# A change to a kernel

A Trainium2 kernel in Tile. Each change is traced through the code before it is run; then its result is given, and at the end why.

## The inputs

From the reference program:

~~~python
D_MODEL = 1024
BATCH = 1
SEQ = 512
DEPTH = 1
N_HEADS_ATTN = 8
HEAD_DIM = 64
V_DIM = 2 * HEAD_DIM
QK_WIDTH = N_HEADS_ATTN * 2 * HEAD_DIM
ATTN_WIDTH = N_HEADS_ATTN * V_DIM
Q_BLOCK = 128
N_BUCKETS = 32
MAX_DISTANCE = 128
CONV_WIDTH = D_MODEL
CONV_K = 3
IN_SPLITS = (QK_WIDTH, 2 * QK_WIDTH, 2 * QK_WIDTH + ATTN_WIDTH,
             2 * QK_WIDTH + ATTN_WIDTH + CONV_WIDTH,
             2 * QK_WIDTH + ATTN_WIDTH + 2 * CONV_WIDTH,
             2 * QK_WIDTH + ATTN_WIDTH + 3 * CONV_WIDTH,
             2 * QK_WIDTH + ATTN_WIDTH + 3 * CONV_WIDTH + D_MODEL)
IN_COLS = 2 * QK_WIDTH + ATTN_WIDTH + 3 * CONV_WIDTH + 2 * D_MODEL
N_GROUPS = 4
EXPERTS_PER_GROUP = 8
N_EXPERTS = N_GROUPS * EXPERTS_PER_GROUP
TOP_K_IN_GROUP = 2
D_EXPERT = 512
EXPERT_BLOCK = 128
LN_EPS = 1e-5
DN_ALPHA = (2 * DEPTH) ** 0.25
DN_BETA = (8 * DEPTH) ** -0.25
kernel_name = "hybrid_diffattn_shortconv_hmoe_deepnorm"
_drawn_inputs = setup_inputs
def setup_inputs(seed: int = 0) -> dict:
    key = jax.random.key(seed)
    ks = jax.random.split(key, 24)
    def nrm(k, shape, scale):
        return jax.random.normal(k, shape, jnp.float32) * scale
    L, D = DEPTH, D_MODEL
    return {
        "x": nrm(ks[0], (BATCH, SEQ, D), 1.0),
        "ln0_g": 1.0 + nrm(ks[1], (D,), 0.02),
        "ln0_b": nrm(ks[2], (D,), 0.02),
        "rel_table": nrm(ks[3], (N_BUCKETS, N_HEADS_ATTN), 0.5),
        "w_in": nrm(ks[4], (L, D, IN_COLS), D ** -0.5),
        "gate_b": nrm(ks[5], (L, 2, D), 0.1),
        "lam_vecs": nrm(ks[6], (L, 4, HEAD_DIM), 0.1),
        "subln_g": 1.0 + nrm(ks[7], (L, V_DIM), 0.02),
        "w_attn_proj": nrm(ks[8], (L, ATTN_WIDTH, D), ATTN_WIDTH ** -0.5),
        "conv_w": nrm(ks[9], (L, CONV_K, CONV_WIDTH), CONV_K ** -0.5),
        "w_conv_proj": nrm(ks[10], (L, CONV_WIDTH, D), CONV_WIDTH ** -0.5),
        "w_out": nrm(ks[11], (L, D, D), D ** -0.5 * DN_BETA),
        "ln1_g": 1.0 + nrm(ks[12], (L, D), 0.02),
        "ln1_b": nrm(ks[13], (L, D), 0.02),
        "w_rg": nrm(ks[14], (L, D, N_GROUPS), D ** -0.5),
        "b_rg": nrm(ks[15], (L, N_GROUPS), 0.01),
        "w_re": nrm(ks[16], (L, D, N_EXPERTS), D ** -0.5),
        "b_re": nrm(ks[17], (L, N_EXPERTS), 0.01),
        "w1": nrm(ks[18], (L, N_EXPERTS, D, D_EXPERT), D ** -0.5),
        "w3": nrm(ks[19], (L, N_EXPERTS, D, D_EXPERT), D ** -0.5),
        "w2": nrm(ks[20], (L, N_EXPERTS, D_EXPERT, D), D_EXPERT ** -0.5 * DN_BETA),
        "ln2_g": 1.0 + nrm(ks[21], (L, D), 0.02),
        "ln2_b": nrm(ks[22], (L, D), 0.02),
    }
def setup_inputs(seed=0):
    import zlib
    import numpy as np
    out = dict(_drawn_inputs(seed))
    spreads = {}
    factors = {'gate_b': 3.258,
     'subln_g': 8.0,
     'b_rg': 192.974,
     'b_re': 21.298,
     'ln2_g': 20.432,
     'ln2_b': 21.196}
    for name, (base, spread) in spreads.items():
        noise = np.random.default_rng([zlib.crc32(name.encode()), seed]).standard_normal(out[name].shape)
        drawn = base * np.exp(spread * noise) if base else spread * noise
        out[name] = __import__('jax').numpy.asarray(drawn.astype(out[name].dtype))
    for name, factor in factors.items():
        out[name] = (out[name] * factor).astype(out[name].dtype)
    return out
~~~

## The kernel

This version passes the check below. Parts that the changes do not touch are left out, as marked.

~~~python
import math
from contextlib import nullcontext
import concourse.bass as bass
from concourse import mybir
F32 = mybir.dt.float32
F32R = mybir.dt.float32r
F16 = mybir.dt.float16
I32 = mybir.dt.int32
AF = mybir.ActivationFunctionType
ALU = mybir.AluOpType
AX = mybir.AxisListType
PSUM = bass.MemoryType.PSUM
DRAM = bass.MemoryType.DRAM
ENG = mybir.EngineType
P = 128
S = 512
D = 1024
NT = S // P
ND = D // P
# ... lines 20 to 27 left out
NE = 32
DE = 512
UP = 4096.0
def trunk(tc, a, out, dbg=None):
    nc = tc.nc
    V, A, T, G, SY = nc.vector, nc.scalar, nc.tensor, nc.gpsimd, nc.sync
# ... lines 34 to 50 left out
    def rsqrt(pool, v, n, tag, by=1.0):
# ... lines 52 to 54 left out
        first = A.activation(y[:], y[:], AF.Exp, scale=-0.5)
# ... lines 56 to 58 left out
        return y, first
# ... lines 60 to 96 left out
    def parts_of(parts):
        return (slice(0, 4), slice(4, 8)) if parts is chunks[0] else (slice(0, 8),)
# ... lines 99 to 115 left out
    for p2 in range(3):
        stream += [f"Q{2 * p2}", f"C{2 * p2}", f"V{p2 + 1}", f"Q{2 * p2 + 1}", f"C{2 * p2 + 1}", f"B{p2}"]
# ... lines 118 to 143 left out
    ps = open_pool("ps", bufs=2, space=PSUM)
# ... lines 145 to 160 left out
        V.tensor_scalar(ve, ve, EPS, None, op0=ALU.add)
# ... lines 162 to 210 left out
    with tc.manual_schedule(engines={ENG.DVE, ENG.Activation, ENG.PE}):
# ... lines 212 to 280 left out
        V.tensor_reduce(ls, lp, axis=AX.X, op=ALU.add)
# ... lines 282 to 321 left out
    def values(p2):
        if p2 == 0:
# ... lines 324 to 361 left out
        V.tensor_tensor(kl[lo], pk[lo], k0[lo].bitcast(F32), op=ALU.subtract)
        V.tensor_tensor(kl[hi], pk[hi], k1[hi].bitcast(F32), op=ALU.subtract)
        return (q0, k0, 0), (q1, k1, 64), kl
    def attention(h, v, qk, when=(4, 9)):
# ... lines 366 to 428 left out
        first, apart = when
        for i in range(NT):
            at = first + apart * i
# ... lines 432 to 434 left out
        later(first + 3 * apart + 24, normed)
# ... lines 436 to 460 left out
    vs, ys = {}, {}
    with tc.manual_schedule(engines={ENG.PE}):
        for what in stream:
# ... lines 464 to 468 left out
            elif what[0] == "C":
                ys[n] = conv(n, conv_in(chunk()))
            else:
                gate(n, ys)
# ... lines 473 to 506 left out
    ps = open_pool("psB", bufs=2, space=PSUM, reuse_waits="tile")
# ... lines 508 to 547 left out
    order = [8 * (2 * b + i) + k for k in range(8) for b in range(2) for i in range(2)]
    wsrc = []
    for e in order:
        if e == order[-2]:
            wsrc.append(None)
        v1, v3 = (a[n][0, e].rearrange("(p j) f -> p j f", p=P) for n in ("w1", "w3"))
        v2 = a["w2"][0, e].rearrange("(j p) d -> p j d", p=P)
# ... lines 555 to 558 left out
        for hf in range(2):
# ... lines 560 to 570 left out
    def load_one(k):
        if wsrc[k] is None:
# ... lines 573 to 592 left out
    ps = open_pool("psE", bufs=1, space=PSUM, reuse_waits="tile")
# ... lines 594 to 612 left out
    cmx, mxf = con2.tile([P, 3], I32, name="cmx"), con2.tile([P, 2], F32, name="mxf")
    ghl = con2.tile([P, NT, NE, 2], F32R, name="ghl")
    def router(t, f):
# ... lines 616 to 619 left out
        if f == 1:
            tiles[t]["turn"] = A.copy(hrT[:], pt[:])
# ... lines 622 to 629 left out
    def statistics(t, between=None):
# ... lines 631 to 635 left out
        if between is not None:
# ... lines 637 to 650 left out
        for hf in range(2):
            js = slice(4 * hf, 4 * hf + 4)
            A.copy(upper(t)[:, js, :], hp[:, js, :])
        for hf in range(1 if t == 3 else 2):
# ... lines 655 to 667 left out
        V.tensor_tensor(lt, plg, lt, op=ALU.add)
# ... lines 669 to 718 left out
        V.tensor_tensor(u, u, w, op=ALU.mult)
# ... lines 720 to 746 left out
    def hot16(xT, n):
        return xT[:, 4:6, :].rearrange("p j q -> p (j q)").bitcast(F16)[:, 0:NT * n * 64].rearrange(
            "p (t n q) -> p t n q", t=NT, n=n)
    def gather_part(gt, hf, n, px, t, parts=(0, 1)):
# ... lines 751 to 753 left out
    def gather_turn(xg, m, xT):
        for hf in range(2):
# ... lines 756 to 759 left out
            for jj in range(4):
                j = 4 * hf + jj
                g, b = gbT[:, 0, j:j + 1], gbT[:, 1, j:j + 1]
                if j in (0, 1, 2, 3, 7):
                    last = A.activation(xT[:, j, :m], px[:, jj, :m], AF.Identity, bias=b, scale=g)
                else:
                    turned = V.tensor_scalar(xT[:, j, :m], px[:, jj, :m], g, b, op0=ALU.mult, op1=ALU.add)
        return last, turned
    def project(c, t0, wh, wl, between=(), parts=None):
        parts = parts or ((0, range(ND)),)
        pds = [ps.tile([P, 512], F32, tag="p1", name="pd", bufs=2)[:, 0:256] for _ in {i for i, _ in parts}]
        between = dict(between)
# ... lines 772 to 788 left out
    with tc.manual_schedule(engines={ENG.PE}):
# ... lines 790 to 801 left out
    tiles = [{} for _ in range(NT)]
    px0 = [ps.tile([P, 512], F32, tag="x", name="px", bufs=2) for _ in range(2)]
    prk = ps.tile([P, 512], F32, tag="p2", name="prk")[:, 0:3 * NE].rearrange("p (t e) -> p t e", t=3)
# ... lines 805 to 820 left out
    def listed(t, out=None):
        out = before(t) if out is None else out
# ... lines 823 to 834 left out
    with tc.manual_schedule(engines={ENG.PE, ENG.Activation}):
# ... lines 836 to 848 left out
    with tc.manual_schedule(engines={ENG.PE, ENG.Activation, ENG.DVE, ENG.Pool}):
# ... lines 850 to 862 left out
        pcn = ps.tile([P, 512], F32, tag="p1", name="pcn", bufs=2)[:, 0:NE]
# ... lines 864 to 883 left out
        for hf in range(2):
# ... lines 885 to 905 left out
        first = big.tile([P, 2048], F32, tag="half", name="first")
# ... lines 907 to 958 left out
    ysbr = pE.tile([P, 2, 512], F32R, name="ysbr", bufs=1)
    xgr = pE.tile([P, D], F32, name="xgr", bufs=1)
    selr, xTr = pE.tile([P, S], F32R, name="selr", bufs=1), pE.tile([P, ND, 64], F32, name="xTr", bufs=1)
    sels = [pE.tile([P, S], F32R, name=f"sel{i}", bufs=1) for i in range(2)]
    yss = [[ysb[:, i, h] for h in range(2)] for i in range(2)]
    lhs = selr[0:NE, 0:P]
    ring += ring0
    acc = hres
    slot = cpk[:, 320:321]
    identr = con2.tile([NE, NE], F32R, name="identr")
    V.tensor_copy(identr[:], cpk[:NE, :NE])
    def up(few, xT, s0, w1, w3, tag="p1", p1=None, js=range(ND)):
        if p1 is None:
            p1 = ps.tile([P, DE], F32, tag=tag, name="p1", bufs=2)
        n = 4 if few else 2
        m, wd = P // n, 2 * DE // n
        for j in js:
            for g in range(n):
                c0 = g * wd % DE
                one = T.matmul(p1[m * g:m * g + m, 0:wd], xT[:, j, s0:s0 + m], (w1, w3)[2 * g // n][j][:, c0:c0 + wd],
                               start=j == 0, stop=j == ND - 1)
                if j == js[0] and g == 0:
                    turns["up"] = one
        return p1
    turns = {"n": 0}
    def act(p1, n):
        hh = first[0:64, 1024:1536]
        A.activation(hh[:, :n], p1[0:64, :n], AF.Silu)
        V.tensor_tensor(hh[:, :n], p1[64:128, :n], hh[:, :n], op=ALU.mult)
        return hh
    def turn(hh, n):
        ph = ps.tile([P, 4, 64], F32, tag="h", name="ph")
        turns["n"] += 1
        c0 = 1536 + 256 * (turns["n"] % 2)
        hT = first[:, c0:c0 + 256].rearrange("p (j q) -> p j q", j=4)
        for jj in range(n):
            one = T.transpose(ph[:, jj, :], hh[:, jj * P:(jj + 1) * P], ident[:64, :64])
        turns["ins"] = one, A.copy(hT[:, :n, :], ph[:, :n, :])
        return hT
    def down_products(few, hT, w2, p2, js=range(4), onto=False):
        for j in js:
            for g in range(4 if few else 2):
                if few:
                    o, l = p2[32 * g:32 * g + 32, 0:256], hT[:, j % 2, 32 * (j // 2):32 * (j // 2) + 32]
                    r = w2[j][:, 256 * g:256 * g + 256]
                else:
                    o, l, r = p2[64 * g:64 * g + 64], hT[:, j, :], w2[j][:, 512 * g:512 * g + 512]
                T.matmul(o, l, r, start=j == 0 and not onto, stop=j == 3)
    def down(hT, w2, y0, y1, gc):
        p2 = ps.tile([P, 512], F32, tag="p2", name="p2")
        down_products(False, hT, w2, p2)
        def parts():
            for y, h, l in ((y0, slice(0, 64), slice(64, 128)), (y1, slice(64, 128), slice(0, 64))):
                A.activation(y[h], p2[h], AF.Copy, scale=gc)
                V.scalar_tensor_tensor(y[l], p2[h], gc, y[h].bitcast(F32), op0=ALU.mult, op1=ALU.subtract)
        return parts
    def spread_sel(lhs, slt, sel):
        pb = ps.tile([P, S], F32, tag="c", name="pb", bufs=2)
        T.matmul(pb[:], lhs, rT[:], start=True, stop=True)
        V.tensor_scalar(sel[:], pb[:], slt, None, op0=ALU.is_equal)
    def spread(parts, piece=slice(0, 8)):
        for hf, t in [(i // NT, i % NT) for i in range(8)][piece]:
            pc = ps.tile([P, 512], F32, tag="cx"[t % 2], name="pc", bufs=2)
            for i, (sel, ys) in enumerate(parts):
                T.matmul(pc[:], sel[:, t * P:(t + 1) * P], ys[hf], start=i == 0, stop=i == len(parts) - 1)
            at = acc[:, t, hf * 512:(hf + 1) * 512]
            added = V.tensor_tensor(at, pc[:], at, op=ALU.add)
        return added
    def row_of(e):
        return bc2(identr[:, e:e + 1], [NE, P])
    def bc2(ap, shape):
        return ap.to_broadcast(shape)
    iota2 = con2.tile([P, 64], F32, name="iota2")
    slot2 = con2.tile([P, 1], F32, name="slot2")
    V.tensor_scalar(iota2[:], iota, 64.0, None, op0=ALU.add)
    V.tensor_scalar(slot2[:], slot, 64.0, None, op0=ALU.add)
    def gate_cols(gt, n, gcols, gc):
        pg = ps.tile([P, 4, 64], F32, tag="h", name="pg")
        for t in range(NT):
            T.matmul(pg[:64 * n, 0, 0:2 * n], gt[:, t, :n, :], gcols[:, t, :, :], start=t == 0, stop=t == NT - 1)
        for i in range(n):
            rows_ = slice(64 * i, 64 * i + 64)
            V.tensor_reduce(gc[rows_], pg[rows_, 0, 2 * i:2 * i + 2], axis=AX.X, op=ALU.add)
    def one_hot(place, n):
        return place[:, 0:NT * n * 64].rearrange("p (t n q) -> p t n q", t=NT, n=n)
    xTs = [xT0, first[:, 0:1024].rearrange("p (j q) -> p j q", j=ND)]
    gc0 = pE.tile([P, 1], F32, name="gc0", bufs=1)
    def word(i, engines=(ENG.PE, ENG.DVE, ENG.Activation)):
        return nc.values_load(cnt[0:1, i:i + 1], engines=list(engines), min_val=0, max_val=4 ** 8 - 1)
    with tc.manual_schedule(engines={ENG.PE}), tc.issue_after(loads0.ins):
        words3 = [word(0)]
        for _ in range(2):
            seen = ps.tile([P, DE], F32, tag="p1", name="seen", bufs=2)
            T.matmul(seen[0:1, 0:1], xTs[0][:, 3, 0:1], xTs[0][:, 7, 0:1], start=True, stop=True)
    G.memset(xgr[:], 0.0)
    G.memset(ysbr[:].bitcast(F32), 0.0)
    every = [ENG.PE, ENG.DVE, ENG.Activation, ENG.Pool, ENG.SP]
    ov = out.rearrange("o (t p) d -> p (o t) d", p=P)
    spare_at = [place(6 * NE + 2 + i) for i in range(4)]
    g2 = spare_at[1].rearrange("p (n d) -> p n d", n=2)
    sm, nmu, ve, y, u = (pE.tile([P, NT, 2], F32, name=n, bufs=1) for n in ("sm", "nmu", "ve", "y2", "u2"))
    def hint(label, after=()):
        for i, eng in enumerate((ENG.PE, ENG.DVE, ENG.Activation)):
            with tc.issue_after(after[i].ins) if after else nullcontext():
                tc.mark_branch_hint_location(label, "LikelyTaken", engines=[eng])
    def down_block(hT, w2, ys, gc, b, tag="p2"):
        p2 = ps.tile([P, 512], F32, tag=tag, name="p2", bufs=1 if tag == "p2" else 2)
        down_products(True, hT, w2, p2)
        def parts():
            ps_ = []
            for g in range(4):
                y, h0, l0 = ((ys[0], 0, 64), (ys[1], 64, 0))[g // 2]
                cs = slice(256 * (g % 2), 256 * (g % 2) + 256)
                h0, l0 = h0 + 32 * b, l0 + 32 * b
                ps_.append((p2[32 * g:32 * g + 32, 0:256], y[h0:h0 + 32, cs], y[l0:l0 + 32, cs]))
            lows = []
            for src, h, l in ps_:
                high = A.activation(h, src, AF.Copy, scale=gc).ins
                for low_ in lows:
                    tc.declare_no_dep(high, low_, reason="other rows or columns")
                lows.append(V.scalar_tensor_tensor(l, src, gc, h.bitcast(F32), op0=ALU.mult, op1=ALU.subtract).ins)
        return parts
    def act32(p1, b):
        hh = first[0:64, 1024 + 256 * b:1280 + 256 * b]
        one = A.activation(hh, p1[0:64, 0:256], AF.Silu)
        turns["act"] = V.tensor_tensor(hh, p1[64:128, 0:256], hh, op=ALU.mult), one
        return hh
    def turned_rows(hf, rows, m):
        px = ps.tile([P, 4, P], F32, tag="x", name="px", bufs=2)
        r0 = rows.base_partition()
        x = rows.rearrange("s (p j) -> s j p", j=ND)
        for jj in range(4):
            T.transpose(px[:, jj, :m], x[:, 4 * hf + jj, :], ident[r0:r0 + m, r0:r0 + m])
        return px
    def gained_rows(hf, px, xT, m):
        for jj in range(4):
            j = 4 * hf + jj
            g, b = gbT[:, 0, j:j + 1], gbT[:, 1, j:j + 1]
            if jj < 2:
# ... lines 1098 to 1108 stand in the diff
            r = slice(64 * n + 32 * (b % 2), 64 * n + 32 * (b % 2) + 32)
            return gts[r, 2 * q + b // 2:2 * q + b // 2 + 1] if q or b > 1 else gc0[r]
        def piece(*at):
            if done:
# ... lines 1113 to 1128 stand in the diff
            hT = turn(hh, 2)
            piece(4, 8)
        else:
            if turn_next:
                px0_ = turned_rows(0, xgs[:, (q + 1) % 2, :], P)
            hT = turn(hh, 2)
# ... lines 1135 to 1165 stand in the diff
    mb, f, pos = places_[:, 0], places_[:, 1], places_[:, 2:4]
    ones = cpk[:, 256:257]
    def last_places():
        G.tensor_tensor(mb, rk[:, :, pair_of[0]], rk[:, :, pair_of[1]], op=ALU.add)
        G.tensor_scalar(mb, mb, 0.0, None, op0=ALU.is_gt)
        pB = ps.tile([P, DE], F32, tag="p1", name="pB", bufs=2)[:, 0:4]
        T.matmul(pB, cpk[:, P:2 * P], mb, start=True, stop=False)
        for t in range(1, NT):
            T.matmul(pB[:, t:], ones.to_broadcast([P, P]), mb[:, t - 1:t].to_broadcast([P, NT - t]),
                     start=False, stop=t == NT - 1)
        turned_ = V.tensor_copy(f, pB)
        with tc.issue_after(turned_.ins):
            last2 = cntf[:, pair_of[0]:pair_of[1] + 1:pair_of[1] - pair_of[0]]
# ... lines 1179 to 1185 stand in the diff
        G.tensor_scalar(pos[:, 0], f, n0, 1.0, op0=ALU.add, op1=ALU.add)
        G.tensor_scalar(pos[:, 1], f, n0, -1.0, op0=ALU.add, op1=ALU.mult)
        G.tensor_scalar(pos[:, 1], pos[:, 1], float(S), None, op0=ALU.add)
        for i in range(2):
            G.tensor_tensor(pos[:, i], pos[:, i], mb, op=ALU.mult)
            G.tensor_tensor(pos[:, i], pos[:, i], rk[:, :, pair_of[i]], op=ALU.add)
    hots = first[64:128, 1024:1536].rearrange("p (k q) -> p k q", q=64)
    low, lowt = places_[64:128, 0], places_[64:128, 1]
    def slot_hots(i):
        G.tensor_copy(low, pos[0:64, i])
        for t in range(NT):
            for h, at in enumerate((low, pos[64:128, i])):
                G.tensor_scalar(hots[:, 2 * t + h], iota[64:128], at[:, t:t + 1], None, op0=ALU.is_equal)
    def slot_tokens(i):
        pid = ps.tile([P, DE], F32, tag="p1", name="pid", bufs=2)[0:64, 0:1]
        for t in range(NT):
            for h, tok in enumerate((lowt, cpk[64:128, 376:380])):
                T.matmul(pid, hots[:, 2 * t + h], tok[:, t:t + 1], start=t + h == 0, stop=t + h == NT)
        token = places_[0:64, 0, 0:1]
        A.copy(token, pid)
        for b in range(2):
            for g in range(4):
                G.tensor_scalar(idx_[32 * g:32 * g + 32, i, b:b + 1], token[32 * b:32 * b + 32], 4.0, float(g),
                                op0=ALU.mult, op1=ALU.add)
    in_order = tc.manual_schedule(engines={ENG.PE, ENG.DVE, ENG.Activation})
    in_order.__enter__()
    for m in range(NE - 2):
        if m % 2 == 0:
            fetch(xgr[:], m + 1)
        expert_flow(m)
        load_weights(6 * m + 6 + NRING)
        if m == 1:
            G.memset(xgs[:, 0, :], 0.0)
            fetch_rows(1)
        if m % 2 == 1:
            fetch_rows(m // 2 + 2)
        if m < 3:
            with tc.issue_after(loads0.ins):
                words3.append(word(m + 1))
        if m == 4:
            last_places()
            G.tensor_scalar(lowt, cpk[64:128, 376:380], -64.0, None, op0=ALU.add)
        for i in range(2):
            if m == 8 + 2 * i:
                slot_tokens(i)
        for i in range(2):
# ... lines 1232 to 1239 stand in the diff
    onehots = spare_at[0][:, 0:512].rearrange("p (i t q) -> p i t q", i=2, t=NT)
    gates_ = small_[0:64, 528:532].rearrange("p (i b) -> p i b", i=2)
    avg, own = small_[:, 0:128], small_[:, 512:516]
    gains = spare_at[0][:, 512:1024].rearrange("p (i d) -> p i d", i=2)
    for i in range(2):
        for t in range(NT):
            G.tensor_scalar(onehots[:, i, t, :], iota, pos[:, i, t:t + 1], None, op0=ALU.is_equal)
        for b in range(2):
            for g in range(2):
                r = slice(64 * i + 32 * b, 64 * i + 32 * b + 32)
                G.tensor_copy(gates_[32 * g:32 * g + 32, i, b:b + 1], gts[r, NE - 2:NE - 1])
    G.tensor_scalar(avg.rearrange("p (n q) -> p n q", n=4), bc(iota[:, 0:32].unsqueeze(1), [4, 32]),
                    cpk[:, 321:322], 0.25, op0=ALU.is_equal, op1=ALU.mult)
    G.tensor_scalar(own, iota[:, 0:4], cpk[:, 381:382], 1.0, op0=ALU.subtract, op1=ALU.is_equal)
    G.tensor_scalar(own, own, 4.0, None, op0=ALU.mult)
    def spread_rows(k):
        tag = ("p1", "p2", "h", "p1")[k]
        pg = ps.tile([P, 512], F32, tag=tag, name="pg", bufs=2 if tag == "p1" else 1)
        for i in range(2):
            T.matmul(pg[:], bc2(identr[0:4, k:k + 1], [4, P]), rows2[i], start=i == 0, stop=i == 1)
        A.copy(g2[:, k // 2, k % 2 * 512:k % 2 * 512 + 512], pg[:])
    def gains_of():
        for g in range(4):
            A.copy(gains[32 * g:32 * g + 32], g2[32 * g:32 * g + 32, :, 256 * g:256 * g + 256])
    eps2 = pE.tile([P, 1], F32, name="eps2", bufs=1)
    G.memset(eps2[:], EPS / ALPHA ** 2)
    def squares(t, ssq):
        V.tensor_scalar(nmu[:, t, 0:1], sm[:, t, 0:1], sm[:, t, 1:2], -1.0 / D, op0=ALU.add, op1=ALU.mult)
        A.activation(ssq, acc[:, t, :], AF.Square, bias=nmu[:, t, 0:1], accum_out=ve[:, t, 0:1])
    def rstds(ts):
        vt, yt, ut = (x[:, ts, 0] for x in (ve, y, u))
        A.activation(yt, vt, AF.Ln, scale=1.0 / D, bias=eps2[:])
        A.activation(yt, yt, AF.Exp, scale=-0.5)
        G.tensor_scalar(vt, vt, 1.0 / D, EPS / ALPHA ** 2, op0=ALU.mult, op1=ALU.add)
        G.tensor_tensor(ut, vt, yt, op=ALU.mult)
        G.tensor_tensor(ut, ut, yt, op=ALU.mult)
        G.tensor_scalar(ut, ut, -0.5, 1.5, op0=ALU.mult, op1=ALU.add)
        G.tensor_tensor(yt, ut, yt, op=ALU.mult)
    def summed_half(t, hf, parts):
        pc = ps.tile([P, 512], F32, tag="cx"[hf], name="pc", bufs=2)
        for i, (sel, ys) in enumerate(parts):
            product = T.matmul(pc[:], sel[:, t * P:(t + 1) * P], ys[hf], start=i == 0, stop=i == len(parts) - 1)
        ah = acc[:, t, hf * 512:(hf + 1) * 512]
        added = V.tensor_tensor_reduce(ah, pc[:], ah, 1.0, 0.0, op0=ALU.add, op1=ALU.add, accum_out=sm[:, t, hf:hf + 1])
        return product, added
    class Slots:
        def __init__(self, i, b):
            self.i, self.b, self.s0 = i, b, 64 * i + 32 * b
            self.sel = onehots[:, i, :, 32 * b:32 * b + 32]
            self.gc = gates_[:, i, b:b + 1]
            self.xs = small_[:, 1024 + 512 * i + 256 * b:1280 + 512 * i + 256 * b]
            o = small_[:, 256 + 128 * i + 64 * b:320 + 128 * i + 64 * b]
            self.idx = idx_[:, i, b:b + 1]
            self.st, self.mv, self.sb, self.vs, self.ys, self.us, self.mb = (
                o[:, 8 * k:8 * k + l] for k, l in enumerate((6, 6, 6, 1, 1, 1, 2)))
            self.w1, self.w3, self.w2 = weights(NE - 2 + i)
            self.xT = xTs[(NE // 2 - 1) % 2]
            self.hh = first[0:64, 1024 + 256 * b:1280 + 256 * b]
        def up(self, js=range(ND)):
            if js[0] == 0:
                self.p1 = ps.tile([P, DE], F32, tag="p1", name="p1", bufs=2)
            up(True, self.xT, self.s0, self.w1, self.w3, p1=self.p1, js=js)
        def silu(self):
            A.activation(self.hh, self.p1[0:64, 0:256], AF.Silu)
        def gated(self):
            V.scalar_tensor_tensor(self.hh, self.p1[64:128, 0:256], self.gc, self.hh, op0=ALU.mult, op1=ALU.mult)
        def gather(self):
            tag = "c" if self.b else ("p2", "x")[self.i]
            self.p2 = ps.tile([P, 512], F32, tag=tag, name="p2", bufs=1 if tag == "p2" else 2)
            for t in range(NT):
                for g in range(4):
                    T.matmul(self.p2[32 * g:32 * g + 32, 0:256], self.sel[:, t], acc[:, t, 256 * g:256 * g + 256],
                             start=t == 0, stop=False)
        def turn(self):
            self.hT = turn(self.hh, 2)
        def down(self):
            down_products(True, self.hT, self.w2, self.p2, onto=True)
        def all(self):
            self.up()
            self.silu()
            self.gated()
            self.gather()
            self.turn()
            self.down()
            exp_tables()
            self.mean()
            self.rstd()
            self.norm()
            A.preload_act_table_set("silu_and_others")
            self.write()
        def mean(self):
            V.bn_stats(self.st, self.p2[:, 0:256])
            V.bn_aggr(self.mv[:, 4:6], self.st)
            V.tensor_scalar(self.mv[:, 0:4], own, self.mv[:, 4:5], None, op0=ALU.mult)
            self.pm = ps.tile([P, 4, 64], F32, tag="h", name="pm")[:, 0, 0:6]
            T.matmul(self.pm, avg, self.mv, start=True, stop=True)
        def rstd(self):
            V.bn_stats(self.sb, self.pm[:, 0:4])
            V.bn_aggr(self.mb, self.sb)
            V.tensor_scalar(self.vs, self.pm[:, 5:6], self.mb[:, 1:2], EPS / ALPHA ** 2, op0=ALU.add, op1=ALU.add)
            V.scalar_tensor_tensor(self.xs, self.p2[:, 0:256], self.mb[:, 0:1], gains[:, 0, :],
                                   op0=ALU.subtract, op1=ALU.mult)
            A.activation(self.ys, self.vs, AF.Ln)
            A.activation(self.ys, self.ys, AF.Exp, scale=-0.5)
        def norm(self):
            ys, vs, us = self.ys, self.vs, self.us
            V.tensor_tensor(us, vs, ys, op=ALU.mult)
            V.scalar_tensor_tensor(us, us, -0.5, ys, op0=ALU.mult, op1=ALU.mult)
            V.scalar_tensor_tensor(ys, us, 1.5, ys, op0=ALU.add, op1=ALU.mult)
            V.scalar_tensor_tensor(self.xs, self.xs, ys, gains[:, 1, :], op0=ALU.mult, op1=ALU.add)
        def write(self):
# ... lines 1351 to 1357 stand in the diff
        with tc.manual_schedule(**by_hand):
            a_.up()
            a_.silu()
            a_.gated()
            for t in range(NT):
                shifted_(t)
# ... lines 1364 to 1371 stand in the diff
            a_.mean()
            a_.rstd()
            A.preload_act_table_set("silu_and_others")
            a_.norm()
            scaled_(0)
            scaled_(1)
            b_.up(range(4, ND))
            b_.silu()
            b_.gated()
# ... lines 1381 to 1388 stand in the diff
            b_.mean()
# ... lines 1390 to 1395 stand in the diff
    def shifted_(t):
        V.scalar_tensor_tensor(ob[t], acc[:, t, :], nmu[:, t, 0:1], g2[:, 0, :], op0=ALU.add, op1=ALU.mult)
    def scaled_(t):
        V.scalar_tensor_tensor(ob[t], ob[t], y[:, t, 0:1], g2[:, 1, :], op0=ALU.mult, op1=ALU.add)
        SY.dma_start(ov[:, t, :], ob[t])
    copied = A.copy(rows2[0], rows_)
    V.tensor_tensor(rows2[1], rows_, rows2[0].bitcast(F32), op=ALU.subtract)
    for t in range(NT):
        for hf in range(2):
            added = summed_half(t, hf, both)
            if t == 0 and hf == 0:
                hint("crowded", (*added, copied))
        if t in (0, 2):
            spread_rows(t)
            spread_rows(t + 1)
        squares(t, sq)
    exp_tables()
    rstds(slice(0, NT))
    A.preload_act_table_set("silu_and_others")
    gains_of()
    in_order.__exit__(None, None, None)
    with tc.If(longest > 128, label="crowded") as crowded:
        fetch(xgr[:], NE - 1)
        with tc.manual_schedule(engines={ENG.PE, ENG.DVE, ENG.Activation}):
            expert_flow(NE - 2, False)
            expert_flow(NE - 1, False)
        A.copy(rows2[0], rows_)
        V.tensor_tensor(rows2[1], rows_, rows2[0].bitcast(F32), op=ALU.subtract)
        spread(both[:1])
        hrow = [place(12 + t // 2)[:, 1024 * (t % 2):1024 * (t % 2) + 1024] for t in range(NT)]
        for t in range(NT):
            SY.dma_start(hrow[t], h1d[t * P:(t + 1) * P, :])
        e1 = pE.tile([P, 1], F32, name="e1", bufs=1)
        V.memset(e1[:], 1.0)
        with tc.For_i(0, NE, 1) as i:
            pick = pE.tile([P, NE], F32, name="pick", bufs=1)
            tmp = first[:, 1024:1024 + NT * NE].rearrange("p (t e) -> p t e", t=NT)
            re, ge_ = pE.tile([P, NT, 1], F32, name="re", bufs=1), pE.tile([P, NT, 1, 2], F32R, name="ge_", bufs=1)
            gef = pE.tile([P, NT, 2], F32, name="gef", bufs=1)
            ce, ci = pE.tile([P, 1], F32, name="ce", bufs=1), pE.tile([P, 1], I32, name="ci", bufs=1)
            V.tensor_scalar(pick[:], iota[:, 0:NE], e1[:], None, op0=ALU.is_equal)
            V.tensor_scalar(lhs, slot[0:NE].to_broadcast([NE, P]), e1[0:NE], None, op0=ALU.is_equal)
            for src, dst in ((rk[:], re[:, :, 0]), (ghl[:, :, :, 0].bitcast(F32), gef[:, :, 0]),
                             (ghl[:, :, :, 1].bitcast(F32), gef[:, :, 1])):
                V.tensor_tensor(tmp, src, bc(pick[:].unsqueeze(1), [NT, NE]), op=ALU.mult)
                V.tensor_reduce(dst, tmp, axis=AX.X, op=ALU.add)
            V.tensor_copy(ge_[:, :, 0, :], gef[:])
            V.tensor_tensor(tmp[:, 0, :], cntf[:], pick[:], op=ALU.mult)
            V.tensor_reduce(ce[:], tmp[:, 0, :], axis=AX.X, op=ALU.add)
            V.tensor_copy(ci[:], ce[:])
            V.tensor_scalar(e1[:], e1[:], 1.0, None, op0=ALU.add)
            n_i = nc.values_load(ci[0:1, 0:1], engines=every, min_val=0, max_val=S)
            with tc.If(n_i > 128):
                for m, (n, jj, w) in enumerate((("w1", 8, 4), ("w3", 8, 4), ("w2", 4, 2))):
                    pat = "o (j p) f -> p (o j) f" if n == "w2" else "o (p j) f -> p (o j) f"
                    v = a[n][0, bass.ds(i, 1)].rearrange(pat, p=P)
                    for hf in range(2):
                        at = (0, 1, 4)[m] + (hf if m == 2 else 2 * hf)
                        SY.dma_start(place(6 + at).rearrange("p (j f) -> p j f", j=w), v[:, w * hf:w * hf + w, :])
                iob, slb = pE.tile([P, 64], F32, name="iob", bufs=1), pE.tile([P, 1], F32, name="slb", bufs=1)
                V.tensor_scalar(iob[:], iota2[:], 64.0, None, op0=ALU.add)
                V.tensor_scalar(slb[:], slot2[:], 64.0, None, op0=ALU.add)
                with tc.For_i(0, S // 64 - 2, 1):
                    gcw = pE.tile([64, 1], F32, tag="gcw", name="gcw")
                    hot = one_hot(sels[0], 1)
                    V.tensor_tensor(hot[:, :, 0, :], bc(re[:], [NT, 64]), bc(iob[:].unsqueeze(1), [NT, 64]),
                                    op=ALU.is_equal)
                    for hf in range(2):
                        px = ps.tile([P, 512], F32, tag="x", name="px", bufs=2)
                        for t in range(NT):
                            T.matmul(px[0:64], hot[:, t, 0, :].bitcast(F32), hrow[t][:, 512 * hf:512 * hf + 512],
                                     start=t == 0, stop=t == NT - 1)
                        V.tensor_copy(xgs[0:64, 0, 512 * hf:512 * hf + 512], px[0:64])
                    gate_cols(hot, 1, ge_[:], gcw)
                    for hf in range(2):
                        gained_rows(hf, turned_rows(hf, xgs[0:64, 0, :], 64), xTs[0], 64)
                    w1, w3, w2 = weights(1)
                    hT = turn(act(up(False, xTs[0], 0, w1, w3), DE), 4)
                    spread_sel(lhs, slb[:], sels[0])
                    down(hT, w2, *yss[0], gcw[:])()
                    spread([(sels[0], yss[0])])
# ... lines 1477 to 1493 left out
    with crowded.Else():
# ... lines 1495 to 1497 left out
_INS = ["x", "ln0_g", "ln0_b", "rel_table", "w_in", "gate_b", "lam_vecs", "subln_g", "w_attn_proj", "conv_w",
        "w_conv_proj", "w_out", "ln1_g", "ln1_b", "w_rg", "b_rg", "w_re", "b_re", "w1", "w3", "w2", "ln2_g", "ln2_b"]
# ... lines 1500 to 1543 left out
~~~

## The check

Each version is built for the chip and then run in the instruction-level simulator with its race detector on. The run must end, and the outputs must be finite and agree with the reference within bounds. A version can fail by a data race, a semaphore race, a deadlock, NaN or inf, wrong values, a read of memory that it has not written, or a refusal by the build. The simulator fills memory that was never written with NaN and refuses most reads of bytes that still belong to an earlier tile. Tile gives a tile its slot at its first write; tiles of one tag take their slots in the order in which the code first writes them, while other ready work may be reordered; a deadlock over slots is found when the kernel is built.

## Change 1, to the kernel above

~~~diff
--- before.py
+++ after.py
@@ -1098,11 +1098,13 @@
                 A.activation(xT[:, j, :m], px[:, jj, :m], AF.Identity, bias=b, scale=g)
             else:
                 V.tensor_scalar(xT[:, j, :m], px[:, jj, :m], g, b, op0=ALU.mult, op1=ALU.add)
+    def n_e_of(m):
+        return (words3[order[m] // 8] >> 2 * (order[m] % 8)) & 3
     def expert_flow(m, spread_too=True):
         e, n, q = order[m], m % 2, m // 2
         xT, xTn, s0 = xTs[q % 2], xTs[(q + 1) % 2], 64 * n
         done = [(sels[i], yss[i]) for i in range(2)] if q and spread_too else None
-        n_e = (words3[e // 8] >> 2 * (e % 8)) & 3
+        n_e = n_e_of(m)
         w1, w3, w2 = weights(m)
         sel, ys, lhs = sels[n], yss[n], row_of(e)
         def gate_of(b):
@@ -1113,16 +1115,11 @@
                 spread(done, slice(*at))
         p1 = up(True, xT, s0, w1, w3)
         hh = act32(p1, 0)
-        hint(f"rest{m}", (turns["up"], *turns["act"]))
+        hint(f"more{m}", (turns["up"], *turns["act"]))
         if m == 0:
             gt0_ = one_hot(sels[1], 2)
             V.tensor_tensor(gt0_, bc(rk[:, :, 0:9:8].unsqueeze(3), [NT, 2, 64]),
                             bc(iota.unsqueeze(1).unsqueeze(1), [NT, 2, 64]), op=ALU.is_equal)
-        p1b = ps.tile([P, DE], F32, tag="p1", name="p1", bufs=2)
-        hhb = first[0:64, 1280:1536]
-        with tc.If(n_e > 0):
-            up(True, xT, s0 + 32, w1, w3, p1=p1b)
-            act32(p1b, 1)
         turn_next = n == 1 and q + 1 < NE // 2
         if n == 0:
             piece(0, 4)
@@ -1135,31 +1132,39 @@
             if turn_next:
                 px1_ = turned_rows(1, xgs[:, (q + 1) % 2, :], P)
                 gained_rows(0, px0_, xTn, P)
+                gained_rows(1, px1_, xTn, P)
         spread_sel(lhs, slot, sel)
-        y = down_block(hT, w2, ys, gate_of(0), 0)
         if m == 0:
             gate_cols(gt0_, 2, ghl[:, :, 0:9:8, :], gc0)
-        with tc.If(n_e > 0):
-            hT = turn(hhb, 2)
-            down_block(hT, w2, ys, gate_of(1), 1, "c")()
-        if n == 1 and turn_next:
-            gained_rows(1, px1_, xTn, P)
-        y()
+        p1b = ps.tile([P, DE], F32, tag="p1", name="p1", bufs=2)
+        with tc.If(n_e > 0, label=f"more{m}") as more:
+            up(True, xT, s0 + 32, w1, w3, p1=p1b)
+            hh = act32(p1b, 1)
+            hint(f"rest{m}", (turns["up"], *turns["act"]))
+            y = down_block(hT, w2, ys, gate_of(0), 0)
+            hTb = turn(hh, 2)
+            y()
+            down_block(hTb, w2, ys, gate_of(1), 1, "c")()
+            with tc.If(n_e > 1, label=f"rest{m}"):
+                rest(m, n, s0, w1, w3, w2, lhs, gate_of)
+        with more.Else():
+            down_block(hT, w2, ys, gate_of(0), 0)()
         if m < 2:
             gained(m, V)
-        with tc.If(n_e > 1, label=f"rest{m}"):
-            for hf in range(2):
-                gained_rows(hf, turned_rows(hf, xgr[s0:s0 + 64, :], 64), xTr, 64)
-            p1 = up(True, xTr, 0, w1, w3, "x")
-            hh = act32(p1, 0)
-            spread_sel(lhs, slot2[:], selr)
-            hT = turn(hh, 2)
-            down_block(hT, w2, [ysbr[:, h] for h in range(2)], gate_of(2), 0)()
-            with tc.If(n_e > 2):
-                p1 = up(True, xTr, 32, w1, w3, "x")
-                hT = turn(act32(p1, 1), 2)
-                down_block(hT, w2, [ysbr[:, h] for h in range(2)], gate_of(3), 1, "c")()
-            spread([(selr, [ysbr[:, h] for h in range(2)])])
+    def rest(m, n, s0, w1, w3, w2, lhs, gate_of):
+        for hf in range(2):
+            gained_rows(hf, turned_rows(hf, xgr[s0:s0 + 64, :], 64), xTr, 64)
+        p1 = up(True, xTr, 0, w1, w3, "x")
+        hh = act32(p1, 0)
+        spread_sel(lhs, slot2[:], selr)
+        hT = turn(hh, 2)
+        ys = [ysbr[:, h] for h in range(2)]
+        down_block(hT, w2, ys, gate_of(2), 0)()
+        with tc.If(n_e_of(m) > 2):
+            p1 = up(True, xTr, 32, w1, w3, "x")
+            hT = turn(act32(p1, 1), 2)
+            down_block(hT, w2, ys, gate_of(3), 1, "c")()
+        spread([(selr, ys)])
     pair_of = order[-2:]
     places_ = pE.tile([P, 4, NT], F32, name="places", bufs=1)
     idx_ = pE.tile([P, 2, 2], I32, name="idx", bufs=1)
@@ -1179,7 +1184,7 @@
             V.tensor_reduce(mxf[:, 0:1], cntf[:], axis=AX.X, op=ALU.max)
             V.tensor_reduce(mxf[:, 1:2], last2, axis=AX.X, op=ALU.max)
             V.scalar_tensor_tensor(cmx[:, 0:1], mxf[:, 1:2], 2.0, mxf[:, 0:1], op0=ALU.mult, op1=ALU.max)
-            V.tensor_copy(cmx[:, 1:3], last2)
+            V.tensor_copy(cmx[:, 1:2], mxf[:, 1:2])
         G.tensor_tensor(f, cpk[:, 376:380], f, op=ALU.subtract)
         G.tensor_scalar(mb, mb, -1.0, 1.0, op0=ALU.mult, op1=ALU.add)
         n0 = cntf[:, pair_of[0]:pair_of[0] + 1]
@@ -1232,8 +1237,8 @@
             if m == 6 + 2 * i:
                 slot_hots(i)
         if m == 12:
-            longest, n_30, n_31 = (nc.values_load(cmx[0:1, i:i + 1], engines=every, min_val=0, max_val=2 * S)
-                                   for i in range(3))
+            longest, longer = (nc.values_load(cmx[0:1, i:i + 1], engines=every, min_val=0, max_val=2 * S)
+                               for i in range(2))
     small_ = spare_at[2]
     rows_ = place(6 * NE - 12)[0:4, 0:512]
     rows2 = [ysbr[0:4, i] for i in range(2)]
@@ -1351,7 +1356,7 @@
             return G.indirect_dma_start(out=out.rearrange("o s (g w) -> (o s g) w", g=4),
                                         out_offset=bass.IndirectOffsetOnAxis(ap=self.idx, axis=0), in_=self.xs,
                                         in_offset=None)
-    by_hand = dict(engines={ENG.PE, ENG.DVE, ENG.Activation, ENG.Pool})
+    by_hand = dict(engines={ENG.PE, ENG.DVE, ENG.Activation})
     both = [(sels[i], yss[i]) for i in range(2)]
     def last_two():
         a_, b_ = Slots(0, 0), Slots(1, 0)
@@ -1364,8 +1369,6 @@
             a_.gather()
             a_.turn()
             a_.down()
-            with tc.If(n_30 > 32):
-                Slots(0, 1).all()
             b_.up(range(0, 4))
             b_.gather()
             exp_tables()
@@ -1381,8 +1384,6 @@
             scaled_(2)
             scaled_(3)
             one = a_.write().ins
-            with tc.If(n_31 > 32):
-                Slots(1, 1).all()
             b_.turn()
             exp_tables()
             b_.down()
@@ -1390,6 +1391,9 @@
             b_.rstd()
             b_.norm()
             other = b_.write().ins
+            with tc.If(longer > 32):
+                for i in range(2):
+                    Slots(i, 1).all()
         tc.declare_no_dep(other, one, reason="the two lists' rows differ")
     ob = [place(6 * NE + 1)[:, 1024:2048], spare_at[3][:, 1024:2048]] + [xgs[:, t, :] for t in range(2)]
     sq = place(6 * NE + 1)[:, 0:1024]
~~~

### Trace

1. Hunks in order.
   - a: adds `n_e_of(m)`, the two-bit block count of expert `order[m]`.
   - b: the hint label becomes `more{m}`. The early `p1b` block is removed.
   - c: `gained_rows(1, px1_, ...)` moves up, and the first `down_block` (tag `p2`) moves into both branches of `more{m}`. The second block (tags `p1`, `h`, `c`) and `rest` nest in the If.
   - d: `rest` becomes a function.
   - e: `cmx[:, 1:2]` now receives the larger of the last two counts.
   - f: two registers, `longest` and `longer`, replace three.
   - g: Pool leaves `by_hand`.
   - h: the two conditional `Slots(i, 1).all()` calls become one trailing block.

2. Names. `rest` is defined after `expert_flow`, but both are closures in one scope and the first call comes in the later `for m in range(NE - 2)` loop. `order[0..3]` is 0, 8, 16, 24, so `words3[0..3]` are needed at m = 0..3. `words3.append(word(m + 1))` at m = 0, 1, 2 supplies indices 1, 2, 3 in time. The words are loaded for PE, DVE and Activation. The If bodies hold `T`, `A` and `V` instructions only, so each engine in them has the register.

3. Could hoisting `gained_rows(1, ...)` overwrite an operand in use? It writes `xTn = xTs[(q + 1) % 2]`, while this expert's `up` reads `xTs[q % 2]`. At q = 0 these are `first[:, 0:1024]` and `xT0`; at q = 1 they swap. The second block still reads `xT`, which is untouched, and `rest` uses `xTr`. The move also frees both `x` slots before `rest` asks for them. Disjoint buffers close this.

4. Scratch inside the branch. The first `hh` is `first[0:64, 1024:1280]`, and it is turned into `hT` before the If. `act32(p1b, 1)` writes columns 1280:1536. `turn` alternates between columns 1536:1792 and 1792:2048. The Python count still rises by four per expert (`hT`, `hTb`, two in `rest`), so `hTb` lands in the half opposite `hT`. At m = 0 that is 1792 for `hT` and 1536 for `hTb`. `rest` reuses 1792 after `hT` has been read by `down_block`; Tile tracks that reuse, since it is a write after a read on one tile.

5. PSUM slots. Inside the If the order is: `p1b` (second `p1` slot, as `act32(p1, 0)` has already read the first), `p2`, `ph` on the single `h` slot, `y()` which reads `p2`, then tag `c`. `rest` takes `x`, `c`, `h`, then `p2` again, whose earlier holder was read by `y()`. Is there a cycle on the one-buffer `p2`? No: its readers precede its next writer in code order on every engine. In Else, `down_block(...)()` allocates and drains at once. At m = 0, `gate_cols` takes `h` after `hT` has been copied out and writes `gc0` before `gate_of(0)` reads it.

6. Hints. `turns["up"]` and `turns["act"]` are reset by the second `up` and `act32`, so the `rest{m}` hint follows instructions of its own block, in the tuple order PE, DVE, Activation. `more.Else()` directly follows its If. Labels are unique for m = 0..31.

7. Count logic. `n_e > 1` implies `n_e > 0`, so nesting `rest` loses no case. The first block runs exactly once on either branch.

8. `if m < 2: gained(m, V)` used to precede `rest` and now follows it. Does `gained` scale `acc` in place, so that the `spread` in `rest` would be scaled too? Its body is left out. In the printed passing version, the spread of `rest` at m = 0 already preceded `gained(1, V)`, and `spread` reaches all four token tiles. The printed lines establish no fault, but this point stays open.

9. Trailing `longer` block. `mxf[:, 1:2]` is reduced before the copy into `cmx[:, 1:2]`. The registers load at m = 12, after m = 4, for `every`, which covers the Pool write. When only one list exceeds 32, the other list's slots 32..63 are also processed. Are their operands written? `gates_` is filled for all i and b, `idx_` for both b, and `onehots` for 64 columns. `pos` gives non-members distinct slots after the members: list 0 counts up from its own count, list 1 counts down from S. `order[-2:]` is 23 and 31, in different groups, so the lists share no token if routing picks one group. Given a zero gate for an empty slot (its production is partly left out), such a row only receives its own normalised value again.

10. Moving `Slots(0, 1)` later. It reads `acc`, `xTs[1]`, the weights of places 180..185, `gains` and `own`. In between, `ob` is written: places 193 and 197 and `xgs`, none named among those operands. `xs` spans 1024 + 512i + 256b with width 256, so the four ranges are disjoint; statistics sit at 256 + 128i + 64b, ending by 512. Tag `c` for its `p2` has two buffers, so a slot is available for each i.

11. Does Silu at the start of `all()` now run with the exp set active? `b_.rstd()` leaves that set, and no preload precedes the block. The Trainium skill's ScalarE page says a back-end pass puts a table load before every activation that needs one, so the cost is time.

12. Output writes. The `scaled_` DMAs, `one` and `other` all write `out`. Only the pair `other`/`one` is declared independent, and its rows differ. The later `write()` calls keep their tracked dependences on `out`. With Pool out of `by_hand`, Tile may order Pool work itself, yet data edges on `xs` and `idx` still bind. The DMA page of the Trainium skill asks for a semaphore wait between dependent DMAs, and those tracked dependences make Tile generate one.

13. Weighing: no printed line yields a certain fault. The riskiest new access is the trailing `Slots(i, 1)` pass over a short list, closed by the distinct `pos` slots and the full `gates_` and `idx_`. The remaining doubt is the order of `gained` against `rest`, which would show as wrong values. The forecast is a pass.

Verdict before the run: it passes the check (chance of passing: 77 in 100).

### Result

The version passed the check. It also gave the right result on a Trainium2 chip.

## Why change 1 passed

A near version deadlocked:

~~~text
DeadlockException: Deadlock detected!
Tile p2_5815 (needed by I-5748, BassTileConditionalBlock from kernel.py::1150) is waiting for a slot of tag 'p2' (without tag= or offset=, a tile's tag is its name) of pool 'psE' (bufs=1); all of that tag's slots are held by p2_5650.
If the tiles on a line above must be live at the same time, raise bufs= for their tag or give some of them another tag.
  line 1520, in kernel: with _tile.TileContext(nc) as tc:
~~~

From that version to this one:

~~~diff
--- before.py
+++ after.py
@@ -1062,7 +1062,6 @@
             with tc.issue_after(after[i].ins) if after else nullcontext():
                 tc.mark_branch_hint_location(label, "LikelyTaken", engines=[eng])
-    def down_block(hT, w2, ys, gc, b, tag="p2", p2=None):
-        if p2 is None:
-            p2 = ps.tile([P, 512], F32, tag=tag, name="p2", bufs=1 if tag == "p2" else 2)
+    def down_block(hT, w2, ys, gc, b, tag="p2"):
+        p2 = ps.tile([P, 512], F32, tag=tag, name="p2", bufs=1 if tag == "p2" else 2)
         down_products(True, hT, w2, p2)
         def parts():
@@ -1139,10 +1138,9 @@
             gate_cols(gt0_, 2, ghl[:, :, 0:9:8, :], gc0)
         p1b = ps.tile([P, DE], F32, tag="p1", name="p1", bufs=2)
-        p2 = ps.tile([P, 512], F32, tag="p2", name="p2", bufs=1)
         with tc.If(n_e > 0, label=f"more{m}") as more:
             up(True, xT, s0 + 32, w1, w3, p1=p1b)
             hh = act32(p1b, 1)
             hint(f"rest{m}", (turns["up"], *turns["act"]))
-            y = down_block(hT, w2, ys, gate_of(0), 0, p2=p2)
+            y = down_block(hT, w2, ys, gate_of(0), 0)
             hTb = turn(hh, 2)
             y()
@@ -1151,5 +1149,5 @@
                 rest(m, n, s0, w1, w3, w2, lhs, gate_of)
         with more.Else():
-            down_block(hT, w2, ys, gate_of(0), 0, p2=p2)()
+            down_block(hT, w2, ys, gate_of(0), 0)()
         if m < 2:
             gained(m, V)
@@ -1359,5 +1357,5 @@
                                         out_offset=bass.IndirectOffsetOnAxis(ap=self.idx, axis=0), in_=self.xs,
                                         in_offset=None)
-    by_hand = dict(engines={ENG.PE, ENG.DVE, ENG.Activation, ENG.Pool})
+    by_hand = dict(engines={ENG.PE, ENG.DVE, ENG.Activation})
     both = [(sels[i], yss[i]) for i in range(2)]
     def last_two():
~~~

The single-buffer tag `p2` could have broken most easily. `rest` needs a `p2` tile in its own `down_block(hT, w2, ys, gate_of(2), 0)()`, and `rest` is now nested inside `more{m}`.

In this version `down_block` creates its tile inside each branch. In the If branch its last reads come in `y()`, which stands before `with tc.If(n_e > 1, label=f"rest{m}")`, so the slot is free when `rest` first writes. The Else branch creates and drains a separate tile.

The near version created `p2` before `more{m}` and passed `p2=p2` to both branches. That one tile still had accessors in Else, after the nested block. A tile's release depends on all its accessors, which is a rule of Tile, so it could not be released before `rest` wanted the slot. The message fits: `p2_5815` is needed by a `BassTileConditionalBlock` at the nested `rest` If and waits for `p2_5650`, which is likely the shared tile. With bufs=1 no order helps.

`p1b` is still created outside, but `rest` takes tag `"x"` for its `up`, so it demands no `p1` slot.

The trace in hindsight. Step 5 decided it: it asked about a cycle on the one-buffer `p2` and closed it with `y()` before `rest` and with Else allocating and draining its own tile. It did not say that a tile shared across both branches would have failed, and the last step named another access as riskiest.

Step 9 is false in "list 1 counts down from S": the code gives `pos[:, 1]` as S - n0 - f for a token in neither list, so it starts from S - n0.

Steps 8 and 10 lean on left-out lines, the body of `gained` and the place numbering in `weights`. The printed lines speak against "places 180..185" in step 10: `wsrc.append(None)` stands before the entries of `order[-2]`, and `rows_ = place(6 * NE - 12)` uses place 180 for other data that is still read after `expert_flow(NE - 2, False)`, so the weights of m = 30 start at place 181; `ob` at places 193 and 197 still misses them. The check's pass closes the slot question. Nothing shown says whether `rest` or the `longer` block was taken on the test inputs.

To carry over. When code that takes a single-buffer PSUM tag moves inside a conditional, check that no tile of that tag created outside it still has accessors later in the block or in its Else; creating the tile in each branch and reading it out before the nested block frees the slot.
